# A change to a kernel

A Trainium2 kernel in Tile. Each change is traced through the code before it is run; then its result is given, and at the end why.

## The inputs

From the reference program:

~~~python
D_MODEL = 1024
BATCH = 1
SEQ = 512
DEPTH = 2
ATTN_WIDTH = D_MODEL // 2
HEAD_DIM = 64
N_ATTN_HEADS = ATTN_WIDTH // HEAD_DIM
CONV_WIDTH = D_MODEL - ATTN_WIDTH
CONV_K = 3
DILATED_BRANCHES = ((128, 1), (512, 4), (2048, 16))
BLOCK = 128
D_FF = 2816
N_SUB = 3
N_MOD = 3
IN_COLS = 3 * ATTN_WIDTH + 3 * CONV_WIDTH
EPS = 1e-6
NEG = -1e30
kernel_name = "hymba_dilated_attn_shortconv_macaron"
_drawn_inputs = setup_inputs
def setup_inputs(seed: int = 0) -> dict:
    key = jax.random.key(seed)
    ks = jax.random.split(key, 14)
    D = D_MODEL
    nrm = jax.random.normal
    return {
        "x": nrm(ks[0], (BATCH, SEQ, D), jnp.float32),
        "c": nrm(ks[1], (BATCH, D), jnp.float32),
        "w_ada": nrm(ks[2], (DEPTH, D, N_SUB * N_MOD * D), jnp.float32) * (0.5 * D ** -0.5),
        "b_ada": nrm(ks[3], (DEPTH, N_SUB * N_MOD * D), jnp.float32) * 0.02,
        "norm_g": 1.0 + 0.02 * nrm(ks[4], (DEPTH, N_SUB, D), jnp.float32),
        "w_in": nrm(ks[5], (DEPTH, D, IN_COLS), jnp.float32) * D ** -0.5,
        "q_norm_g": 1.0 + 0.02 * nrm(ks[6], (DEPTH, HEAD_DIM), jnp.float32),
        "k_norm_g": 1.0 + 0.02 * nrm(ks[7], (DEPTH, HEAD_DIM), jnp.float32),
        "conv_w": nrm(ks[8], (DEPTH, CONV_K, CONV_WIDTH), jnp.float32) * CONV_K ** -0.5,
        "conv_b": nrm(ks[9], (DEPTH, CONV_WIDTH), jnp.float32) * 0.02,
        "w_out": nrm(ks[10], (DEPTH, D, D), jnp.float32) * D ** -0.5,
        "ffn_w1": nrm(ks[11], (DEPTH, 2, D, 2 * D_FF), jnp.float32) * D ** -0.5,
        "ffn_w2": nrm(ks[12], (DEPTH, 2, D_FF, D), jnp.float32) * D_FF ** -0.5,
    }
def setup_inputs(seed=0):
    import zlib
    import numpy as np
    out = dict(_drawn_inputs(seed))
    spreads = {}
    factors = {'norm_g': 3.993, 'q_norm_g': 34.151, 'k_norm_g': 34.321, 'conv_b': 29.23}
    for name, (base, spread) in spreads.items():
        noise = np.random.default_rng([zlib.crc32(name.encode()), seed]).standard_normal(out[name].shape)
        drawn = base * np.exp(spread * noise) if base else spread * noise
        out[name] = __import__('jax').numpy.asarray(drawn.astype(out[name].dtype))
    for name, factor in factors.items():
        out[name] = (out[name] * factor).astype(out[name].dtype)
    return out
~~~

## The kernel

This version passes the check below.

~~~python
import math
from contextlib import ExitStack, nullcontext
import numpy as np
import concourse.bass as bass
import concourse.tile as tile
from concourse import mybir
from concourse._compat import with_exitstack
F32 = mybir.dt.float32
F32R = mybir.dt.float32r
BF16 = mybir.dt.bfloat16
I32 = mybir.dt.int32
AF = mybir.ActivationFunctionType
ALU = mybir.AluOpType
AX = mybir.AxisListType
D = 1024
S = 512
DEPTH = 2
KD = D // 128
HEADS = 8
HD = 64
DFF = 2816
NF = DFF // 128
EPS = 1e-6
NEG = -1e30
NP = NF // 2
PARTS = ((0, 4), (4, 4), (8, 3))
MIXER = (("heads", 0), ("heads", 1), ("conv", 0), ("heads", 2), ("heads", 3), ("conv", 1), ("conv", 2), ("conv", 3))
SUMMED = 1536
ROOTED = 2560
DRAINED = 3328
PACE = 768
LATER = 2048
EARLY = 128
AHEAD = 2
LOADED = 2
SUMS = 2
MOVING = {2: 0, 1: 1, 3: 2, 5: 3, 7: 4, 6: 5, 4: 6, 11: 1, 12: 0, 13: 1, 14: 0, 21: 6, 22: 2, 23: 6, 24: 2}
SPLIT = 3
HALVES = (slice(0, 256), slice(256, 512))
def _units(t):
    for l in range(DEPTH):
        for s in range(3):
            if s == 1:
                for kind, n in MIXER:
                    if kind == "heads":
                        for u in range(4):
                            yield ("qkv", l, n, u), t["w_qkv"][l, n, u], 768
                    else:
                        for c in (2, 1, 0):
                            yield ("gcu", l, n, c), t["w_gcu"][l, n, c], D
                for j in range(KD):
                    yield ("out", l, j), t["w_out"][l, j], D
                continue
            which = s // 2
            for group in _ffn_order():
                for u in group:
                    if u[0] == "part":
                        p = u[1]
                        for j in range(KD):
                            src = t["w2a"][l, which, p, j] if p < 2 else t["w2b"][l, which, j]
                            yield ("w2", l, which, p, j), src, 2 * PARTS[p][1] * 128
                    elif u[1] < 20:
                        yield ("w1", l, which, *u), t["w1"][l, which, u[0]], D
def _ffn_order():
    order = [[(0, 11), (0, 12)], [(0, 13), (0, 14)], [(0, 21), (0, 22)], [(0, 23), (0, 24)], [(1, 1), (1, 2)]]
    ends = [p0 + n - 1 for p0, n in PARTS]
    for n in range(1, NP - 2):
        order += [[(n, 5)], [(n, 6)]]
        if n - 1 in ends:
            order += [[("part", ends.index(n - 1))]]
        order += [[u] for u in ((n + 1, 1), (n, 7), (n + 1, 2), (n, 4), (n, 3))]
    n, m = NP - 2, NP - 1
    order += [[u] for u in ((n, 5), (n, 6), (m, 1), (n, 7), (m, 2), (m, 5), (m, 6), (n, 4), (m, 7), (n, 3), (m, 4),
                            (m, 3))]
    return order + [[("part", len(PARTS) - 1)]]
@with_exitstack
def trunk(ctx: ExitStack, tc: tile.TileContext, t: dict):
    nc = tc.nc
    PSUM = bass.MemoryType.PSUM
    base = ctx.enter_context(tc.tile_pool(name="base", bufs=1))
    wp = ctx.enter_context(tc.tile_pool(name="wp", bufs=1))
    tmp = ctx.enter_context(tc.tile_pool(name="tmp", bufs=1))
    psum = ctx.enter_context(tc.tile_pool(name="psum", bufs=1, space=PSUM))
    def acc_bank():
        return psum.tile([128, 512], F32, name="acc", tag="acc", bufs=6)
    def tp_bank(dt=F32):
        return psum.tile([128, 512], dt, name="tp", tag="tp", bufs=2)
    s_bank = acc_bank
    def half_kb(name):
        return tmp.tile([128, S], F32, name=name, tag="ev", bufs=8)
    def sums():
        return tmp.tile([128, S], F32, name="ssq", tag="ssq", bufs=1)
    cb = base.tile([128, D], F32, name="cb")
    x = [base.tile([128, S], F32, name=f"x{j}") for j in range(KD)]
    par = base.tile([128, t["par"].shape[1]], F32, name="par")
    b_ada = par[:, 0:144].rearrange("p (l s m j) -> p l s m j", l=DEPTH, s=3, m=3)
    norm_g = par[:, 144:192].rearrange("p (l s j) -> p l s j", l=DEPTH, s=3)
    conv_w = par[:, 192:216].rearrange("p (l j k) -> p l j k", l=DEPTH, j=4)
    conv_b = par[:, 216:224].rearrange("p (l j) -> p l j", l=DEPTH)
    ident = base.tile([128, 128], F32, name="ident")
    mask = base.tile([128, 512], F32, name="mask")
    identr = base.tile([128, 128], F32R, name="identr")
    ones = base.tile([128, 1], F32, name="ones")
    nc.vector.memset(ones, 1.0)
    row = base.tile([1, 128], F32, name="row")
    nc.vector.memset(row, 1.0)
    qkg = base.tile([128, DEPTH, 4, HD], F32, name="qkg")
    def late_constants():
        nc.sync.dma_start(mask, t["mask"])
        nc.sync.dma_start(qkg.rearrange("p l q h -> p (l q h)"), t["qkg"].to_broadcast([128, DEPTH * 4 * HD]))
        nc.vector.tensor_copy(identr, ident)
        for l in range(DEPTH):
            nc.vector.tensor_scalar(qkg[:, l, 0:2], qkg[:, l, 0:2], HD ** -0.5, None, op0=ALU.mult)
    def raw_tile():
        return wp.tile([128, 1024], F32, name="raw", tag="raw", bufs=5)
    def load(src, n=1024):
        raw = raw_tile()[:, :n]
        nc.sync.dma_start(raw, src)
        return raw
    def halves(key, raw, n=1024):
        pool, bufs = place.get(key, (wp, 4))
        hi = pool.tile([128, 1024], F32R, name="whi", tag="whi", bufs=bufs)[:, :n]
        lo = pool.tile([128, 1024], F32R, name="wlo", tag="wlo", bufs=bufs)[:, :n]
        nc.scalar.activation(hi, raw, AF.Copy)
        nc.vector.tensor_tensor(out=lo, in0=raw, in1=hi.bitcast(F32), op=ALU.subtract)
        return hi, lo
    order = list(_units(t))
    loaded, fetched = {}, []
    blocks = {}
    sum_pool = []
    def add_block(out, src):
        nc.gpsimd.dma_start(out, src, accum_op=ALU.add)
    def load_unit(key, src, n):
        if key[0] != "w1":
            return load(src, n)
        b11, b12, b21, b22 = (src[b] for b in range(4))
        pair, which = key[:4], key[4]
        if which > 10:
            return load(src[which - 11])
        b = blocks.setdefault(pair, {})
        if which == 1:
            b[11] = sum_pool[0].tile([128, 1024], F32, name="left", tag="left", bufs=3)
            nc.sync.dma_start(b[11], b11)
            return b[11]
        if which == 5:
            b["sum"] = sum_pool[0].tile([128, 1024], F32, name="sum", tag="sum", bufs=2)
            nc.sync.dma_start(b["sum"], b21)
            add_block(b["sum"], b22)
            return b["sum"]
        if which == 2:
            b[12] = load(b12)
            return b[12]
        return load(b22) if which == 4 else None
    def split_unit(key, raw, src, n):
        if key[0] != "w1" or key[4] > 10:
            return halves(key, raw, n)
        pair, which = key[:4], key[4]
        b = blocks[pair]
        if which == 6:
            raw = b.pop("sum")
        elif which == 7:
            raw = b.pop(11)
        elif which == 3:
            raw = blocks.pop(pair)[12]
        out = halves(key, raw)
        if which == 1:
            nc.scalar.activation(raw, raw, AF.Copy, scale=-1.0)
        elif which == 5:
            nc.vector.tensor_tensor(out=raw, in0=raw, in1=b[11], op=ALU.add)
            add_block(b[11], src[2])
        elif which == 6:
            nc.vector.tensor_tensor(out=b[12], in0=b[12], in1=raw, op=ALU.subtract)
        return out
    place = {}
    lead = [AHEAD, LOADED, SUMS]
    hold = [len(order)]
    def fetch(upto):
        for i in range(min(upto + lead[1] + lead[2], len(order))):
            key, src, n = order[i]
            if i not in loaded and (i < upto + lead[1] or key[0] == "w1" and key[4] == 5):
                loaded[i] = load_unit(key, src, n)
        for i in range(len(fetched), min(upto, hold[0])):
            key, src, n = order[i]
            fetched.append(split_unit(key, loaded[i], src, n))
            loaded[i] = None
    used = [0]
    def weights(*key):
        i = used[0]
        used[0] += 1
        assert order[i][0] == key, (order[i][0], key)
        fetch(i + 1 + lead[0])
        return fetched[i]
    steps = []
    def after(columns, step):
        steps.append([columns, step])
    def tick(columns):
        if steps:
            steps[0][0] -= columns
            while steps and steps[0][0] <= 0:
                over, step = steps.pop(0)
                step()
                if steps:
                    steps[0][0] += over
    def flush():
        while steps:
            steps.pop(0)[1]()
    def bulk(out, a, b, first, last):
        product(out, a, b, first, last)
        tick(out.shape[-1])
    def product(out, a, b, first, last):
        nc.tensor.matmul(out, a[0], b[0], start=first, stop=False)
        nc.tensor.matmul(out, a[0], b[1], start=False, stop=False)
        nc.tensor.matmul(out, a[1], b[0], start=False, stop=last)
    def shared_bulk(out, a, b, first):
        for i, (p, q) in enumerate(((a[0], b[0]), (a[0], b[1]), (a[1], b[0]))):
            nc.tensor.matmul(out, p, q, start=first and i == 0, stop=i == 2, skip_group_check=True)
        tick(out.shape[-1])
    mods = {}
    def mod_tile(l, s):
        raw = base.tile([128, 3, KD], F32, name=f"mod{l}{s}")
        fin = base.tile([128, 3, KD], F32, name=f"fin{l}{s}")
        mods[l, s] = raw, fin
        return raw, fin
    def ada_load(l, s, m, j):
        w = wp.tile([128, D], F32, name="ada", tag="ada", bufs=2)
        nc.sync.dma_start(w, t["w_ada"][l, (s * 3 + m) * KD + j])
        return w
    def ada_job(w, l, s, m, j):
        raw, _ = mods[l, s]
        nc.vector.scalar_tensor_tensor(w, w, 1.0, cb, op0=ALU.mult, op1=ALU.mult,
                                       accum_out=raw[:, m, j:j + 1])
    def ada_norm(l, s, j):
        raw, fin = mods[l, s]
        nc.vector.tensor_tensor(out=fin[:, 0:2, j], in0=raw[:, 0:2, j], in1=b_ada[:, l, s, 0:2, j], op=ALU.add)
        nc.vector.scalar_tensor_tensor(fin[:, 1, j], fin[:, 1, j], 1.0, norm_g[:, l, s, j],
                                       op0=ALU.add, op1=ALU.mult)
    def ada_gate(l, s):
        raw, fin = mods[l, s]
        nc.vector.tensor_tensor(out=fin[:, 2], in0=raw[:, 2], in1=b_ada[:, l, s, 2], op=ALU.add)
        if s != 1:
            nc.vector.tensor_scalar(fin[:, 2], fin[:, 2], 0.5, None, op0=ALU.mult)
    jobs = []
    ended = []
    ready = []
    def next_job(n=1):
        for _ in range(n):
            if jobs:
                fetch_job(2)
                f, args = jobs.pop(0)
                w = ready.pop(0)
                with tc.issue_after(ended[0].ins) if ended else nullcontext():
                    f(*w, *args)
    def fetch_job(n):
        for f, args in jobs[len(ready):n]:
            ready.append([ada_load(*args)] if f is ada_job else [])
    def later(l, s):
        def gate(l, s):
            for j in range(KD):
                jobs.append((ada_job, (l, s, 2, j)))
            jobs.append((ada_gate, (l, s)))
        def norm(l, s):
            mod_tile(l, s)
            for j in range(KD):
                for m in range(2):
                    jobs.append((ada_job, (l, s, m, j)))
            jobs.append((ada_norm, (l, s, slice(0, KD))))
        if s == 0:
            gate(l, 0 if l == 0 else 1)
            if l == 0:
                norm(l, 1)
                gate(l, 1)
            norm(l, 2)
            if l > 0:
                gate(l, 2)
        elif l + 1 < DEPTH:
            gate(l, 2)
            norm(l + 1, 0)
            gate(l + 1, 0)
            norm(l + 1, 1)
    def rsqrt(ss, n, inv):
        def small(dt=F32):
            return tmp.tile([128, 8], dt, name="sm", tag="sm", bufs=24)[:, :n]
        def product(p, q):
            o = small()
            nc.vector.tensor_tensor(out=o, in0=p, in1=q, op=ALU.mult)
            return o
        def line(p, k, c, dt=F32):
            o = small(dt)
            nc.vector.tensor_scalar(o, p, k, c, op0=ALU.mult, op1=ALU.add)
            return o
        def joined(p, c, q, op):
            o = small()
            nc.vector.scalar_tensor_tensor(o, p, c, q, op0=op, op1=ALU.mult)
            return o
        a = line(ss, inv, EPS)
        y = line(a.bitcast(I32), -0.5, float(0x5F1FFFF9), I32).bitcast(F32)
        k = 0.703952253
        y = joined(joined(product(y, y), -k, a, ALU.mult), k * 2.38924456, y, ALU.add)
        e = product(product(y, y), a)
        return joined(product(line(e, 0.375, -1.25), e), 1.875, y, ALU.add)
    def squares(acc, j, cols):
        if j == 0:
            nc.scalar.activation(acc[:, cols], x[j][:, cols], AF.Square)
            return
        sq = half_kb("sq")[:, :cols.stop - cols.start]
        nc.scalar.activation(sq, x[j][:, cols], AF.Square)
        nc.vector.tensor_tensor(out=acc[:, cols], in0=acc[:, cols], in1=sq, op=ALU.add)
    def inv_rms(acc, n):
        ss = tp_bank()
        for i in range(n):
            nc.tensor.matmul(ss[:, i:i + 1], acc[:, i * 128:(i + 1) * 128], ones, start=(i == 0), stop=(i == n - 1),
                             skip_group_check=True)
        return rsqrt(ss[:, 0:n], n, 1.0 / D)
    def spread(r, rb=None):
        n = r.shape[-1]
        rb = tp_bank() if rb is None else rb
        for i in range(n):
            nc.tensor.transpose(rb[:, i * 128:(i + 1) * 128], r[:, i:i + 1].to_broadcast([128, 128]), ident)
        return rb[:, :n * 128]
    def new_h():
        two = [base.tile([128, 14 * S], F32R, name="h", tag="h", bufs=2) for _ in range(2)]
        return [two[k // 2][:, k % 2 * 7 * S:(k % 2 + 1) * 7 * S] for k in range(KD // 2)] + two
    def plain(h):
        hh = [h[k // 2][:, k % 2 * 1024:k % 2 * 1024 + 512] for k in range(KD)]
        hl = [h[k // 2][:, k % 2 * 1024 + 512:k % 2 * 1024 + 1024] for k in range(KD)]
        return hh, hl
    def moving(h, k, which):
        o = MOVING[which] * 512
        return h[k][:, o:o + 256], h[k][:, o + 256:o + 512]
    def scaled(z, l, s, rb, cols, j):
        nc.vector.scalar_tensor_tensor(z, x[j][:, cols], mods[l, s][1][:, 1, j:j + 1], rb, op0=ALU.mult, op1=ALU.mult)
    def shifted(hi, lo, l, s, z, j):
        shift = mods[l, s][1][:, 0, j:j + 1]
        nc.scalar.activation(hi, z, AF.Identity, bias=shift)
        nc.vector.scalar_tensor_tensor(lo, z, shift, hi.bitcast(F32), op0=ALU.add, op1=ALU.subtract)
    def modulate(h, l, s, rb, cols, j):
        hh, hl = plain(h)
        z = half_kb("z")[:, :cols.stop - cols.start]
        scaled(z, l, s, rb, cols, j)
        shifted(hh[j][:, cols], hl[j][:, cols], l, s, z, j)
    class Blocks:
        def __init__(self, l, s, h, pool, first):
            self.l, self.s, self.h, self.pool = l, s, h, pool
            self.first = [v.rearrange("p (k i n) -> p k i n", k=2, i=2) for v in first]
            self.late = {}
            self.made = set()
        def shift(self, out, z, j):
            nc.scalar.activation(out, z, AF.Identity, bias=mods[self.l, self.s][1][:, 0, j:j + 1])
        def early(self, rb, k):
            z = half_kb("z").rearrange("p (i n) -> p i n", i=2)
            v = self.first[k // 2][:, k % 2]
            for i, j in enumerate((2 * k + 1, 2 * k)):
                scaled(z[:, i], self.l, self.s, rb, HALVES[0], j)
                self.shift(v[:, i], z[:, i], j)
            to = self.h[k][:, 0:1024].rearrange("p (c i n) -> p c i n", c=2, i=2)
            split(to[:, :, 0], to[:, :, 1], v)
        def put(self, two, which, v):
            o = MOVING[which] * 512
            to = self.h[KD // 2 + two].rearrange("p (k c) -> p k c", k=2)[:, :, o:o + 512]
            split(to[:, :, 0:256], to[:, :, 256:512], v)
        def combine(self, out, a, b):
            nc.vector.tensor_tensor(out=out, in0=a, in1=b, op=ALU.subtract)
        def second(self, rb, two):
            b12, b22 = [self.pool.tile([128, S], F32, name="tv", tag="tv", bufs=4)
                        .rearrange("p (k n) -> p k n", k=2) for _ in range(2)]
            for i, v in enumerate((b12, b22)):
                for k in range(2):
                    j = 4 * two + 2 * k + i
                    scaled(v[:, k], self.l, self.s, rb, HALVES[1], j)
                    self.shift(v[:, k], v[:, k], j)
                self.put(two, 21 + i, v)
            self.late[two] = b12, b22, half_kb("t").rearrange("p (k n) -> p k n", k=2)
            self.made.update((p, two) for p in (21, 22, 23, 24, 3))
        def t1(self, two):
            b12, b22, t = self.late[two]
            self.combine(t, b12, self.first[two][:, :, 1])
            self.put(two, 5, t)
            self.made.add((5, two))
        def t2(self, two):
            b12, b22, t = self.late[two]
            self.combine(t, b22, t)
            self.put(two, 6, t)
            self.made.add((6, two))
        def t3(self, two):
            b12, b22, t = self.late[two]
            self.combine(b12, b12, b22)
            self.put(two, 7, b12)
            self.made.add((7, two))
        def t4(self, two):
            b12, b22, t = self.late[two]
            self.combine(t, self.first[two][:, :, 0], t)
            self.put(two, 4, t)
            self.made.add((4, two))
    def split(hi, lo, v):
        nc.scalar.activation(hi, v, AF.Copy)
        return nc.vector.tensor_tensor(out=lo, in0=v, in1=hi.bitcast(F32), op=ALU.subtract)
    class Tail:
        blocks = []
        def __init__(self, l, s):
            self.l, self.s = l, s
            self.nl, self.ns = (l, s + 1) if s < 2 else (l + 1, 0)
            self.last = self.nl == DEPTH
            if not self.last:
                self.acc = sums()
        def add(self, j, ps, cols, done):
            gate = mods[self.l, self.s][1][:, 2, j:j + 1]
            nc.vector.scalar_tensor_tensor(x[j][:, cols], ps, gate, x[j][:, cols], op0=ALU.mult, op1=ALU.add)
            if done and self.last:
                nc.sync.dma_start(t["out"][j][:, cols], x[j][:, cols])
            elif done:
                squares(self.acc, j, cols)
        def run(self, ks, key, done, pool=None, side_by_side=0, late=None, then=None):
            ws = {}
            n = len(ks) + (late is not None)
            def products(ps, j, cols, which):
                for i in which:
                    a = [w[:, i * 128:(i + 1) * 128] for w in ws[j]]
                    bulk(ps, a, [v[:, cols] for v in ks[i]], i == 0, i == n - 1)
            def part(j, cols):
                ps = acc_bank()[:, :cols.stop - cols.start]
                products(ps, j, cols, range(n))
                self.add(j, ps, cols, done)
            full = KD - SPLIT if done else KD
            j0 = 0
            if side_by_side:
                banks = [acc_bank() for _ in range(2)]
                for j in range(2):
                    ws[j] = weights(*key, j)
                    products(banks[j], j, slice(0, S), range(n - side_by_side))
                if late:
                    ks.append(late())
                for j in range(2):
                    products(banks[j], j, slice(0, S), range(n - side_by_side, n))
                    self.add(j, banks[j], slice(0, S), done)
                if then:
                    then()
                j0 = 2
            for j in range(j0, full):
                if not done:
                    next_job()
                ws[j] = weights(*key, j)
                part(j, slice(0, S))
                if not done and j < KD - 1:
                    next_job()
            if full == KD:
                return None
            for j in range(full, KD):
                ws[j] = weights(*key, j)
            fetch(used[0] + (4 if key[0] == "out" else 4 - SPLIT))
            h = blocks = None
            if not self.last:
                h = new_h()
                blocks = Blocks(self.nl, self.ns, h, *pool()) if self.ns != 1 else None
            def norm(cols):
                r = []
                after(SUMMED, lambda: r.append(inv_rms(self.acc[:, cols], 2)))
                after(SUMMED if blocks and cols.start else ROOTED, lambda: r.append(spread(r[0])))
                return r
            def change(half, r):
                for j in range(KD):
                    after(EARLY, lambda j=j: modulate(h, self.nl, self.ns, r[1], HALVES[half], j))
            r = None
            for cols in HALVES:
                for j in range(full, KD):
                    part(j, cols)
                if self.last:
                    continue
                flush()
                r = norm(cols)
                if cols.start:
                    continue
                if blocks:
                    for k in range(KD // 2):
                        after(EARLY, lambda k=k, r=r: blocks.early(r[1], k))
                else:
                    change(0, r)
            if blocks:
                self.blocks[:] = [blocks]
                for two in range(2):
                    after(EARLY, lambda two=two: blocks.second(r[1], two))
                for step in (blocks.t1, blocks.t2, blocks.t3):
                    for two in range(2):
                        after(LATER, lambda step=step, two=two: step(two))
            elif not self.last:
                change(1, r)
            return h
    def evacuation(l, which, hid_pool):
        banks, sums_of = {}, {}
        hid = {}
        waiting = []
        def opened():
            while waiting:
                in_halves(*waiting.pop(0))
        def silu(v):
            nc.scalar.activation(v, v, AF.Silu)
        def added(n, i, bank):
            v = sums_of[n, i]
            nc.vector.tensor_tensor(out=v, in0=bank, in1=v, op=ALU.add)
            return v
        def copied(n, i):
            sums_of[n, i] = half_kb("ev")
            nc.scalar.activation(sums_of[n, i], banks[n, "a"], AF.Copy)
        def hidden(n, half, gate, up):
            v = half_kb("hid")
            nc.vector.tensor_tensor(out=v, in0=up, in1=gate, op=ALU.mult)
            if hid_pool:
                in_halves(n, half, v)
            else:
                waiting.append((n, half, v))
        def in_halves(n, half, v):
            if n not in hid:
                hp = hid_pool[0]
                hid[n] = [hp.tile([128, 2, S], F32R, name=m, tag=m, bufs=PARTS[0][1]) for m in ("hidh", "hidl")]
            a, b = [z[:, :, HALVES[half]] for z in hid[n]]
            ended[:] = [split(a, b, v.rearrange("p (f n) -> p f n", f=2))]
        def done(n, p):
            if p == 1:
                copied(n, 1)
            elif p == 2:
                silu(added(n, 1, banks.pop((n, "b"))))
            elif p == 6:
                copied(n, 2)
            elif p == 7:
                copied(n, 3)
                added(n, 3, banks[n, "c"])
            elif p == 4:
                hidden(n, 0, sums_of.pop((n, 1)), banks.pop((n, "a")))
            elif p == 3:
                gate = added(n, 2, banks.pop((n, "c")))
                silu(gate)
                hidden(n, 1, gate, sums_of.pop((n, 3)))
                sums_of.pop((n, 2))
            elif p in (12, 22):
                sums_of[n, p] = half_kb("ev")
                nc.scalar.activation(sums_of[n, p], banks.pop((n, BANKS[p])), AF.Silu)
            elif p in (14, 24):
                hidden(n, p // 20, sums_of.pop((n, p - 2)), banks.pop((n, BANKS[p])))
        return banks, done, hid, opened
    BANKS = {1: "a", 6: "a", 7: "a", 4: "a", 2: "b", 5: "c", 3: "c",
             11: 11, 12: 11, 13: 21, 14: 21, 21: 12, 22: 12, 23: 22, 24: 22}
    kept = {}
    class Feed:
        def __init__(self, l, which, h, group, banks):
            self.h, self.group, self.banks = h, group, banks
            self.opened = set()
            self.ws = []
            for n, p in group:
                if p == 11:
                    hold[0] = used[0] + 4
                self.ws.append(kept.pop(p) if p > 20 else weights("w1", l, which, n, p))
                if 10 < p < 20:
                    kept[p + 10] = self.ws[-1]
                if p in (1, 2, 5, 11, 13, 21, 23):
                    banks[n, BANKS[p]] = acc_bank()
                    self.opened.add((n, p))
        def step(self, k):
            for (n, p), w in zip(self.group, self.ws):
                while (2 < p < 10 or p > 20) and (p, k // 2) not in Tail.blocks[0].made:
                    steps.pop(0)[1]()
                for f in range(2):
                    o = (f * 4 + k) * 128
                    shared_bulk(self.banks[n, BANKS[p]][:, f * 256:f * 256 + 256], [v[:, o:o + 128] for v in w],
                                moving(self.h, k, p), (n, p) in self.opened and k == f == 0)
    def feed(l, which, h, group, banks, done):
        f = Feed(l, which, h, group, banks)
        for k in range(KD // 2):
            f.step(k)
        for n, p in group:
            done(n, p)
        if group[-1][1] > 20:
            release(group[-1][1] == 24)
    def release(last):
        if last:
            hold[0] = len(order)
            for two in range(2):
                after(LATER, lambda two=two: Tail.blocks[0].t4(two))
        else:
            hold[0] += 2
        fetch(used[0] + (AHEAD if last else 2))
    def ffn(l, s, h, carried, groups=()):
        which = s // 2
        tail = Tail(l, s)
        later(l, s)
        pool = []
        banks, done, hid, opened = evacuation(l, which, pool)
        todo = _ffn_order()
        if groups:
            todo = todo[groups[1]:]
            groups[0](banks, done)
        while todo[0][0] != (1, 4):
            feed(l, which, h, todo.pop(0), banks, done)
        flush()
        carried.close()
        stack = ExitStack()
        pool.append(stack.enter_context(tc.tile_pool(name="hid", bufs=1)))
        opened()
        for at, group in enumerate(todo):
            if group[0][0] != "part":
                feed(l, which, h, group, banks, done)
                if group[0][1] in (7, 3):
                    left = len(jobs) - (2 * KD - 1) * sum(g[0][0] == "part" and g[0][1] < len(PARTS) - 1 for g in todo[at:])
                    places = sum(g[0][1] in (7, 3) for g in todo[at:])
                    next_job(max(0, -(-left // places)))
                continue
            p = group[0][1]
            p0, np = PARTS[p]
            ks = [[z[:, f] for z in hid[n]] for n in range(p0, p0 + np) for f in range(2)]
            def room():
                hp = pool[0]
                return (stack.enter_context(tc.tile_pool(name="next", bufs=1)),
                        [hp.tile([128, D], F32, name="hva", tag=m, bufs=PARTS[0][1]) for m in ("hidh", "hidl")])
            out = tail.run(ks, ("w2", l, which, p), p == len(PARTS) - 1, room, 2 if p == len(PARTS) - 1 else 0)
        assert not jobs, len(jobs)
        return out, stack
    def mixer(l, s, h):
        hh, hl = plain(h)
        spare = [z[:, 4 * S:] for z in h[:KD // 2]]
        turns = {"v": 0, "abb": 0}
        def spare_part(name, n):
            i = turns[name]
            turns[name] = (i + 1) % (12 if name == "v" else 6)
            per = 3 * S // n
            return spare[i // per + (0 if name == "v" else 2)][:, i % per * n:i % per * n + n]
        tail = Tail(l, s)
        mix = ExitStack()
        mp = mix.enter_context(tc.tile_pool(name="mix", bufs=1))
        finished = set()
        y = {}
        def project(g):
            ws = [weights("qkv", l, g, u) for u in range(4)]
            qk, v = [], []
            for pair in ((0, 1), (2, 3)):
                if g == 0 and pair[0]:
                    flush()
                banks = [acc_bank()[:, :384] for _ in pair]
                for k in range(KD):
                    o = (k % 2) * 384
                    for b, ps in zip(pair, banks):
                        tb = slice(b * 128, (b + 1) * 128)
                        bulk(ps, (hh[k][:, tb], hl[k][:, tb]), [w[:, o:o + 384] for w in ws[k // 2]],
                             k == 0, k == KD - 1)
                ss = tmp.tile([128, 8], F32, name="sm", tag="sm", bufs=24)
                raw = []
                for i, ps in enumerate(banks):
                    sq = mp.tile([128, 256], F32, name="qq", tag="qq", bufs=2)
                    nc.scalar.activation(sq, ps[:, 0:256], AF.Square)
                    nc.vector.reduce_sum(ss[:, 4 * i:4 * i + 4], sq.rearrange("p (a h) -> p a h", h=HD), axis=AX.X)
                    vt = spare_part("v", 256).rearrange("p (i m h) -> p i m h", i=2, m=2)
                    split(vt[:, :, 0], vt[:, :, 1], ps[:, 256:384].rearrange("p (i h) -> p i h", h=HD))
                    v.append(vt)
                    qn = mp.tile([128, 256], F32, name="qn", tag="qn", bufs=3).rearrange("p (a h) -> p a h", h=HD)
                    nc.vector.tensor_tensor(out=qn, in0=ps[:, 0:256].rearrange("p (a h) -> p a h", h=HD),
                                            in1=qkg[:, l], op=ALU.mult)
                    raw.append(qn)
                r = rsqrt(ss, 8, 1.0 / HD)
                for i, qn in enumerate(raw):
                    nc.vector.tensor_tensor(out=qn, in0=qn, op=ALU.mult,
                                            in1=r[:, 4 * i:4 * i + 4, None].to_broadcast([128, 4, HD]))
                    qt = mp.tile([128, 6, 2, HD], F32R, name="qk", tag="qk", bufs=4)
                    split(qt[:, 0:2, 0], qt[:, 0:2, 1], qn[:, 0:2])
                    split(qt[:, 2:4], qt[:, 4:6], qn[:, 2:4, None, :].to_broadcast([128, 2, 2, HD]))
                    qk.append(qt)
            return qk, v
        def attend(g, qk, v):
            y[g] = mp.tile([128, S], F32, name="ya", tag="y", bufs=8)
            stacks = [[None] * 3 for _ in range(2)]
            probs, moved = {}, {}
            def lift(i, n):
                stacks[i][n] = stack(qk, i + 2 * n)
            def soften(b, i):
                probs[b, i] = softmax(b, stacks[i])
            def turn(b, i):
                half = b // 2
                if b % 2 == 0:
                    moved[half, i] = [mp.tile([128, 4, 256], F32R, name=n, tag=n, bufs=2) for n in ("ph", "pl")]
                    for z in moved[half, i]:
                        nc.gpsimd.memset(z[:, 2 * half + 1, 0:128].bitcast(F32), 0.0)
                p = probs.pop((b, i))
                pt = tp_bank()
                for c in range(b + 1):
                    nc.tensor.transpose(pt[:, c * 128:(c + 1) * 128], p[:, c * 128:(c + 1) * 128], ident)
                hi, lo = [z[:, 0:b + 1, (b % 2) * 128:(b % 2 + 1) * 128] for z in moved[half, i]]
                split(hi, lo, pt[:, :(b + 1) * 128].rearrange("p (c n) -> p c n", n=128))
            def weigh(half, i):
                ps = s_bank()[:, :256]
                n = 2 * half + 2
                for c in range(n):
                    for m, z in enumerate(moved[half, i]):
                        nc.tensor.matmul(ps, v[c][:, i], z[:, c], start=c == m == 0, stop=c == n - 1 and m == 1)
                rows, others = slice(64 * i, 64 * i + 64), slice(64 - 64 * i, 128 - 64 * i)
                out = y[g][rows, HALVES[half]]
                nc.scalar.activation(out, ps[others], AF.Copy)
                nc.vector.tensor_tensor(out=out, in0=ps[rows], in1=out, op=ALU.add)
            todo = [(lift, i, n) for n in range(3) for i in range(2)]
            todo += [(soften, b, i) for b in range(2) for i in range(2)]
            todo += [(turn, 0, 0), (turn, 0, 1), (soften, 2, 0), (turn, 1, 0), (soften, 2, 1), (turn, 1, 1),
                     (soften, 3, 0), (weigh, 0, 0), (soften, 3, 1), (weigh, 0, 1)]
            todo += [(turn, b, i) for b in (2, 3) for i in range(2)]
            todo += [(weigh, 1, i) for i in range(2)]
            for n, (f, *args) in enumerate(todo):
                after(PACE if n else DRAINED, lambda f=f, args=args: f(*args))
            after(0, lambda: finished.add(g))
        def stack(qk, c):
            ps = tp_bank(F32R)
            for b in range(4):
                nc.tensor.transpose(ps[:, b * 128:(b + 1) * 128], qk[b][:, c], identr)
            st = spare_part("abb", S)
            nc.scalar.activation(st, ps.bitcast(F32), AF.Copy)
            return st
        def softmax(b, stacks):
            a, b1, b2 = stacks
            w = (b + 1) * 128
            n = max(w, 256)
            ps = s_bank()
            nc.tensor.matmul(ps[:, :n], a[:, b * 128:w], b1[:, :n], start=True, stop=False)
            nc.tensor.matmul(ps[:, :n], a[:, b * 128:w], b2[:, :n], start=False, stop=True)
            p = half_kb("p")[:, :w]
            m = tmp.tile([128, 8], F32, name="sm", tag="sm", bufs=24)
            nc.vector.tensor_tensor_reduce(out=p, in0=ps[:, :w], in1=mask[:, 512 - w:], scale=-1.0,
                                           scalar=3.0e38, op0=ALU.add, op1=ALU.min, accum_out=m[:, 0:1])
            nc.scalar.activation(p, p, AF.Exp, bias=m[:, 0:1], scale=-1.0, accum_out=m[:, 1:2])
            nc.vector.reciprocal(m[:, 2:3], m[:, 1:2])
            nc.vector.tensor_scalar(p, p, m[:, 2:3], None, op0=ALU.mult)
            return p
        def conv(j):
            ps = [None] * 3
            for c in (2, 1, 0):
                w = weights("gcu", l, j, c)
                p = acc_bank()
                for k in range(KD):
                    bulk(p, [v[:, k * 128:(k + 1) * 128] for v in w], (hh[k], hl[k]), k == 0, k == KD - 1)
                ps[c] = p
            gb, gc, u = ps
            cu = mp.tile([128, S + 2], F32, name="cu", tag="cu", bufs=1)
            nc.gpsimd.memset(cu[:, 0:2], 0.0)
            nc.scalar.activation(cu[:, 2:], u, AF.Copy)
            nc.vector.tensor_tensor(out=cu[:, 2:], in0=gc, in1=cu[:, 2:], op=ALU.mult)
            yt = mp.tile([128, S], F32, name="yc", tag="y", bufs=8)
            cw = conv_w[:, l, j]
            nc.scalar.activation(yt, cu[:, 2:], AF.Identity, bias=conv_b[:, l, j:j + 1], scale=cw[:, 2:3])
            nc.vector.scalar_tensor_tensor(yt, cu[:, 1:S + 1], cw[:, 1:2], yt, op0=ALU.mult, op1=ALU.add)
            nc.vector.scalar_tensor_tensor(yt, cu[:, 0:S], cw[:, 0:1], yt, op0=ALU.mult, op1=ALU.add)
            nc.vector.tensor_tensor(out=yt, in0=gb, in1=yt, op=ALU.mult)
            y[4 + j] = yt
        for kind, n in MIXER:
            if kind == "heads":
                attend(n, *project(n))
            else:
                conv(n)
        while finished < {0, 1, 2}:
            steps.pop(0)[1]()
        ks = []
        yh, yl = hh, hl
        yh[0], yl[0] = [tmp.tile([128, S], F32R, name="y0", tag="ev", bufs=8) for _ in range(2)]
        def halved(i, k):
            split(yh[i], yl[i], y[k])
            return yh[i], yl[i]
        for i, k in enumerate((4, 5, 6, 7, 0, 1, 2)):
            ks.append(halved(i, k))
        stack = ExitStack()
        op = []
        def last_heads():
            flush()
            return halved(KD - 1, 3)
        def room():
            mix.close()
            open_sums()
            op.append(stack.enter_context(tc.tile_pool(name="out", bufs=1)))
            for j in range(KD - SPLIT, KD):
                place["out", l, j] = op[0], SPLIT
        return tail.run(ks, ("out", l), True, lambda: (op[0], first_tiles(op[0])), 1, last_heads, room), stack
    def first_tiles(pool):
        return [pool.tile([128, D], F32, name="hva", tag="hva", bufs=2) for _ in range(2)]
    def open_sums():
        sum_stack.append(ExitStack())
        sum_pool[:] = [sum_stack[0].enter_context(tc.tile_pool(name="sum", bufs=1))]
    sum_stack = []
    mod_tile(0, 0)
    open_sums()
    stack = ExitStack()
    sp = stack.enter_context(tc.tile_pool(name="start", bufs=1))
    ada = []
    def load_ada():
        ada.append(sp.tile([128, 2, D], F32, name="ada", tag="ada", bufs=3))
        nc.sync.dma_start(ada[-1], t["w_ada"][0, 0:2 * KD].rearrange("(m j) p n -> j p m n", m=2)[len(ada) - 1])
    c = [half_kb("c")[0:1] for _ in range(2)]
    for half in range(2):
        nc.sync.dma_start(c[half], t["c"][:, half * 512:half * 512 + 512])
    load_ada()
    for j in range(KD):
        nc.sync.dma_start(x[j], t["xT"][j])
        if j == 3:
            nc.sync.dma_start(ident, t["ident"])
            nc.sync.dma_start(par, t["par"])
    load_ada()
    lead[:] = 0, 0, 0
    fetch(4)
    for half in range(2):
        ps = acc_bank()
        cols = slice(half * 512, half * 512 + 512)
        nc.tensor.matmul(ps, row, c[half], start=True, stop=True)
        nc.scalar.activation(cb[:, cols], ps, AF.Silu)
    for m in range(2):
        ada_job(ada[0][:, m], 0, 0, m, 0)
    acc = sums()
    for j in range(KD):
        squares(acc, j, slice(0, S))
    load_ada()
    load_ada()
    rb = spread(inv_rms(acc, 4), acc_bank())
    h = new_h()
    first = Blocks(0, 0, h, sp, first_tiles(sp))
    Tail.blocks[:] = [first]
    def side_by_side(banks, done):
        plain_groups = _ffn_order()[:4]
        feeds = [Feed(0, 0, h, sum(plain_groups[i:i + 2], []), banks) for i in (0, 2)]
        for k in range(KD // 2):
            for j in (2 * k, 2 * k + 1):
                for m in range(2) if j else ():
                    ada_job(ada[j][:, m], 0, 0, m, j)
                if j and len(ada) < KD:
                    load_ada()
            ada_norm(0, 0, slice(2 * k, 2 * k + 2))
            first.early(rb[:, 0:256], k)
            feeds[0].step(k)
            if k % 2:
                first.second(rb[:, 256:512], k // 2)
                feeds[1].step(k - 1)
                feeds[1].step(k)
        lead[:] = AHEAD, LOADED, SUMS
        for step in (first.t1, first.t2, first.t3):
            for two in range(2):
                after(LATER, lambda step=step, two=two: step(two))
        for group in plain_groups:
            for n, p in group:
                done(n, p)
        release(True)
        late_constants()
    groups = (side_by_side, 4)
    for l in range(DEPTH):
        for s in range(3):
            if s == 1:
                stack.close()
                sum_stack.pop().close()
                h, stack = mixer(l, s, h)
            else:
                h, stack = ffn(l, s, h, stack, groups)
                groups = ()
    stack.close()
    sum_stack.pop().close()
def _mask():
    p = np.arange(128)[:, None]
    s = np.arange(512)[None, :]
    dist = 384 + p - s
    n = np.zeros((128, 512), np.int64)
    for window, dilation in ((128, 1), (512, 4), (2048, 16)):
        n += (dist >= 0) & (dist <= window) & (dist % dilation == 0)
    return np.where(n > 0, np.log(np.maximum(n, 1)), NEG).astype(np.float32)
def _laid_out(inp):
    c = np.ascontiguousarray
    a = {k: np.asarray(v) for k, v in inp.items()}
    out = {}
    out["c"] = c(a["c"].reshape(1, D))
    out["xT"] = c(a["x"][0].T.reshape(KD, 128, S))
    out["w_ada"] = c(a["w_ada"].transpose(0, 2, 1).reshape(DEPTH, 72, 128, D))
    out["par"] = c(np.concatenate([
        a["b_ada"].reshape(DEPTH * 72, 128).T,
        a["norm_g"].reshape(DEPTH * 3 * KD, 128).T,
        a["conv_w"].reshape(DEPTH, 3, 4, 128).transpose(3, 0, 2, 1).reshape(128, 24),
        a["conv_b"].reshape(DEPTH * 4, 128).T], axis=1))
    out["ident"] = np.eye(128, dtype=np.float32)
    out["mask"] = _mask()
    q, k = a["q_norm_g"], a["k_norm_g"]
    out["qkg"] = c(np.stack([q, q, k, k], axis=1).reshape(1, DEPTH * 4 * HD))
    w = a["w_in"]
    qkv = w[:, :, :1536].reshape(DEPTH, 4, 2, 128, 3, 4, 128)
    out["w_qkv"] = c(qkv.transpose(0, 5, 1, 3, 2, 4, 6).reshape(DEPTH, 4, 4, 128, 768))
    gcu = w[:, :, 1536:].reshape(DEPTH, KD, 128, 3, 4, 128)
    out["w_gcu"] = c(gcu.transpose(0, 4, 3, 2, 1, 5).reshape(DEPTH, 4, 3, 128, D))
    wo = a["w_out"].reshape(DEPTH, KD, 128, KD, 128)
    wo = np.concatenate([wo[:, 4:], wo[:, :4]], axis=1)
    out["w_out"] = c(wo.transpose(0, 3, 2, 1, 4).reshape(DEPTH, KD, 128, D))
    w1 = a["ffn_w1"].reshape(DEPTH, 2, KD // 2, 2, 128, 2, NP, 2, 128)
    out["w1"] = c(w1.transpose(0, 1, 6, 5, 3, 4, 7, 2, 8).reshape(DEPTH, 2, NP, 4, 128, D))
    w2 = a["ffn_w2"].reshape(DEPTH, 2, NF, 128, KD, 128)
    wa = w2[:, :, :16].reshape(DEPTH, 2, 2, 8, 128, KD, 128)
    out["w2a"] = c(wa.transpose(0, 1, 2, 5, 4, 3, 6).reshape(DEPTH, 2, 2, KD, 128, D))
    out["w2b"] = c(w2[:, :, 16:].transpose(0, 1, 4, 3, 2, 5).reshape(DEPTH, 2, KD, 128, 768))
    return out
def kernel(**inputs):
    import concourse.bacc as bacc
    from concourse.bass_utils import run_bass_kernel_spmd as run
    nc = bacc.Bacc("TRN2", target_bir_lowering=False, num_devices=1, dynamic_dma_scratch_size=1024)
    arrays, aps = {}, {}
    for name, a in _laid_out(inputs).items():
        arrays[f"in_{name}"] = a
        aps[name] = nc.dram_tensor(f"in_{name}", a.shape, F32, kind="ExternalInput").ap()
    aps["out"] = nc.dram_tensor("out_0", (KD, 128, S), F32, kind="ExternalOutput").ap()
    with tile.TileContext(nc) as tc:
        trunk(tc, aps)
    r = run(nc, [arrays], core_ids=[0])
    out = r.results[0]["out_0"]
    return np.ascontiguousarray(out.reshape(D, S).T)[None]
~~~

## The check

Each version is built for the chip and then run in the instruction-level simulator with its race detector on. The run must end, and the outputs must be finite and agree with the reference within bounds. A version can fail by a data race, a semaphore race, a deadlock, NaN or inf, wrong values, a read of memory that it has not written, or a refusal by the build. The simulator fills memory that was never written with NaN and refuses most reads of bytes that still belong to an earlier tile. Tile gives a tile its slot at its first write; tiles of one tag take their slots in the order in which the code first writes them, while other ready work may be reordered; a deadlock over slots is found when the kernel is built. The race detector takes semaphore waits and drains, with what follows from them, as order. Queue order serves between TensorE's matmuls and transposes, except in the row-tile case below; on another engine it does not order a compute instruction's write after an earlier compute instruction's read, whatever the distance. It also counts as data races, when nothing orders them, two engines on one PSUM bank and 32-partition quadrant, reads included; two matmuls from different row tiles of one tiling mode into one bank and quadrant; and two Pool instructions in which different Q7 cores both read or both write the same 16 partitions, the cores being counted from each operand's start partition. A wait on an engine's compute instruction covers its earlier compute instructions. Most reads of SBUF or PSUM bytes last written under another tensor's name are refused, padding included.

## Change 1, to the kernel above

~~~diff
--- before.py
+++ after.py
@@ -594,13 +594,19 @@
         stack = ExitStack()
         pool.append(stack.enter_context(tc.tile_pool(name="hid", bufs=1)))
         opened()
+        share = 0
+        jobs_after_gate = len(jobs) - KD - 1
         for at, group in enumerate(todo):
             if group[0][0] != "part":
                 feed(l, which, h, group, banks, done)
-                if group[0][1] in (7, 3):
-                    left = len(jobs) - (2 * KD - 1) * sum(g[0][0] == "part" and g[0][1] < len(PARTS) - 1 for g in todo[at:])
-                    places = sum(g[0][1] in (7, 3) for g in todo[at:])
-                    next_job(max(0, -(-left // places)))
+                left = len(jobs) - (2 * KD - 1) * sum(g[0][0] == "part" and g[0][1] < len(PARTS) - 1 for g in todo[at:])
+                places = sum(g[0][0] != "part" for g in todo[at:])
+                share += max(0, left) / places
+                if l == 0 and len(jobs) > jobs_after_gate:
+                    share = 1
+                if share >= 1 or places == 1:
+                    next_job(round(share))
+                    share = 0
                 continue
             p = group[0][1]
             p0, np = PARTS[p]
~~~

### Trace

1. The diff has one hunk, inside `ffn`.
- Before the loop, `share = 0` and `jobs_after_gate = len(jobs) - KD - 1` are set. They are Python numbers and touch no buffer.
- Inside the loop, the test `group[0][1] in (7, 3)` goes. `left` is now computed after every non-part group, `places` counts all non-part groups left, and `share` accumulates `left / places`. While `l == 0 and len(jobs) > jobs_after_gate`, `share` is forced to 1. `next_job(round(share))` runs at 1 or more, or at the last place. What moves is the position of `ada_job`, `ada_norm` and `ada_gate` on VectorE, and of the `ada_load` DMAs (pool `wp`, tag `ada`, 2 slots). No PSUM bank, tag, shape or explicit semaphore changes.

2. The job counts come first. A `gate` is 8 `ada_job` plus one `ada_gate`, so 9. A `norm` is 16 plus one, so 17.
- l=0, s=0: gate(0,0), norm(0,1), gate(0,1), norm(0,2), which is 52.
- l=0, s=2: gate(0,2), norm(1,0), gate(1,0), norm(1,1), also 52.
- l=1, s=0: gate(1,1), norm(1,2), gate(1,2), which is 35.
- l=1, s=2: the branch `elif l + 1 < DEPTH` is false, so 0.
No `next_job` stands between `later(l, s)` and the loop. The mixer's `tail.run` passes `done` True, which skips both `next_job` calls. So `jobs_after_gate` is 43, 43, 26 and -9.

3. The group counts follow. `todo` starts at (1,4) when the loop begins. With `NP` 11, what remains is (1,4), (1,3); seven groups for each n from 2 to 8; and twelve closing groups. That is 2 + 49 + 12 = 63 non-part groups. `ends` is [3, 7, 10], so part 0 comes after (4,5), (4,6): 2 + 7 + 7 + 2 = 18 groups precede it. Part 1 follows the same place at n=8. Part 2 is last.

4. Question: is the gate of this sublayer written before part 0 reads it? The reader is `gate = mods[self.l, self.s][1][:, 2, j:j + 1]` in `Tail.add`. Tile can only order a read after writes that the code has already issued, so a late `ada_gate` would mean a read of unwritten bytes.
- l=0, first trip: `len(jobs)` 52 > 43, so `share = 1` and one job pops, leaving 51.
- Ninth trip: 44 > 43, so the ninth job, `ada_gate`, pops and 43 remain.
- Tenth trip: 43 > 43 is false, so the forcing stops.
Nine trips out of eighteen suffice, so the write precedes part 0. The line `jobs.append((ada_gate, (l, s)))` comes ninth, which matches `KD + 1`.

5. The forcing is limited to l == 0, so l=1 needs its own check. For l=1, s=0, part 0 reads the gate of mods[1,0]. That gate was queued in ffn(0,2) by `gate(l + 1, 0)`. For l=1, s=2 the reader wants mods[1,2], queued in ffn(1,0) by `gate(l, 2)` under `if l > 0`. The gate of mods[1,1], which the second mixer reads, is queued in ffn(1,0) too; that of mods[0,1] in ffn(0,0). All these hold if every queue is emptied before its ffn ends.

6. Does each queue empty? Middle trips, l=0: on the tenth, `left` = 43 - 15·2 = 13 and `places` = 54, so `share` = 0.24. The next four add 0.245, 0.25, 0.255 and 0.26, giving about 1.25; `round` yields 1, 42 jobs remain and `share` returns to 0. Each of parts 0 and 1 takes 8 + 7 = 15 jobs through `next_job()` in `run`, matching `2 * KD - 1`.
Last trip, (10,3): `places` = 1, parts 0 and 1 are past, and part 2 is excluded by `g[0][1] < len(PARTS) - 1`. So `left = len(jobs)` and `share` is at least that. `round(share)` is not below the integer `left`, and surplus calls stop at `if jobs:`. `assert not jobs` therefore holds.

7. For l=1, s=0, `left` starts at 5 and `share` at 5/63, crossing 1 after about twelve trips. The last trip takes the rest in the same way. For l=1, s=2, `max(0, left)` is 0 throughout, `next_job(round(0.0))` runs no trip, and nothing fails. `places` includes the current group, so no division by zero occurs. Rounding 1.6 up to 2 can take a job reserved for a part; the part then merely finds an empty list later.

8. Are the norms ready for part 2? `early`, `second` and `modulate` read mods[nl, ns] from the steps queued in part 2's `run`. Each norm for the next sublayer was in the queue emptied at (10,3), before part 2 begins. For s=0 that is norm(0,1) at l=0; at l=1, s=0 the next is mods[1,1], whose norm came from ffn(0,2). For ffn(0,2) it is norm(1,0). The order within the list also keeps each `ada_norm` behind its sixteen `ada_job`, since `jobs.pop(0)` takes from the front.

9. The `ada` slots: `fetch_job(2)` loads only up to two entries of `ready`, and `ready.pop(0)` pairs with `jobs.pop(0)` at every call. Could a denser schedule hold three tiles? A third load is issued only after the first job has been emitted, because `jobs[len(ready):n]` is empty while `ready` has two. Its DMA waits for a VectorE job that stands earlier in the code. Gate and norm jobs put an empty list into `ready`, so pairing stays correct.

10. Could the extra edges close a cycle? `tc.issue_after(ended[0].ins)` ties a job to the last `split` subtraction. The first call is now after (1,4) instead of (1,3). By then `opened()` has run the waiting halves of n=0, and `done` for p == 4 has run `hidden(1, 0, …)`, which sets `ended`. Both lie before the job in the code. The later calls, such as after (2,5), see an `ended` set earlier still. The wait chain is weight DMA on SP, `ada` slot, job, `ended`, matmuls of a past group, and weights loaded before. Each link points backwards, so no cycle arises.

11. VectorE neighbours: `ada_job` writes `w` in place and `raw[:, m, j:j + 1]`, bytes that no feed or evacuation instruction touches. Between two VectorE operations the Trainium skill warns that the pipeline flush does not make a read after a write safe. Here `ada_gate` reads `raw` through tracked tiles, so the generated waits cover it. All SBUF operands start at partition 0, which rules out the different-quadrant hazard. No ScalarE, Pool or PSUM access is added or moved.

12. Weighing: no fault was found. The riskiest access is part 0's read of the gate in `Tail.add` at l=0, closed by `if l == 0 and len(jobs) > jobs_after_gate:`, which places all nine gate jobs in the first nine of eighteen groups. The emptying at the end is closed by `places == 1`. The values are the same sums in the same order. The forecast is that the version should pass.

Verdict before the run: it passes the check (chance of passing: 95 in 100).

### Result

The version passed the check. It also gave the right result on a Trainium2 chip.

## Why change 1 passed

A near version read memory that it had not written, or went out of bounds:

~~~text
RuntimeError: Attempt to read data for sbuf tensor fin00_86 (id: 23) accessed memory that's uninitialized
~~~

From that version to this one:

~~~diff
--- before.py
+++ after.py
@@ -596,4 +596,5 @@
         opened()
         share = 0
+        jobs_after_gate = len(jobs) - KD - 1
         for at, group in enumerate(todo):
             if group[0][0] != "part":
@@ -602,4 +603,6 @@
                 places = sum(g[0][0] != "part" for g in todo[at:])
                 share += max(0, left) / places
+                if l == 0 and len(jobs) > jobs_after_gate:
+                    share = 1
                 if share >= 1 or places == 1:
                     next_job(round(share))
~~~

The case could most easily break at part 0 of `ffn(0,0)`, where `Tail.add` reads `mods[self.l, self.s][1][:, 2, j:j + 1]`. Only `ada_gate` writes that column, ninth in the queue after eight `ada_job` entries. Eighteen non-part groups precede part 0. `if l == 0 and len(jobs) > jobs_after_gate:` with `share = 1` pops one job after each of the first nine, 52 down to 43, so the gate is issued before the read.

The near version lacks the forcing and `jobs_after_gate`. There `left` starts at 52 - 30 = 22 over 63 places, so `share` passes 1 every third group: six jobs by part 0. `run` adds one `next_job()` before `part(0, ...)`, making seven of nine. The message names `fin00`, the tile of `mods[0, 0]`; it does not name the reader, but the count leaves that first `add`.

The rule comes from the code and the message: a read written in the code before its writer finds unwritten bytes, and Tile's waits cannot repair that order. The original kernel's larger batches after 7 and 3 groups were spread over fewer places.

At l=1, and for every next norm, the queue is emptied earlier: at `places == 1` the share is at least `left`, and `assert not jobs` confirms it. The passing run and the chip agree.

The trace in hindsight. Step 4 decided it: nine forced pops (52 to 43) against eighteen groups before part 0, with `ada_gate` ninth. The recount of 63 groups, 15 jobs per part and the 0.24 to 1.25 run in steps 3 and 6 holds. Step 7 has a false aside: "Rounding 1.6 up to 2 can take a job reserved for a part". While a part lies ahead, at least 18 places remain and `left / places` stays below 0.3 after the forcing, and near 0.08 at l=1, so `share` stays below 1.5 and `round` gives 1. It changes nothing. Step 10's "The first call is now after (1,4)" holds only at l=0; at l=1, s=0 the first job pops on the twelfth trip, after (4,1), where `ended` is also set. The pass settles the doubts of steps 9 and 10 over `ada` slots and `issue_after` edges for this program.

To carry over. When a change respaces queued jobs among groups, count the jobs popped before each reader of a job's result, first reader included, as well as whether the queue is empty at the end.
